# A change to a kernel

A Trainium2 kernel in raw Bass. Each change is traced through the code before it is run; then its result is given, and at the end why.

## The inputs

From the reference program:

~~~python
D_MODEL = 1024
BATCH = 1
SEQ = 256
DEPTH = 1
ATT_Q_HEADS = 8
ATT_KV_HEADS = 2
ATT_HEAD_DIM = 64
WINDOW = 128
ATT_BLOCK = 128
GLA_HEADS = 4
GLA_DK = 64
GLA_DV = 128
GLA_GATE_RANK = 16
GLA_GATE_NORMALIZER = 16.0
GLA_CHUNK = 64
N_EXPERTS = 32
TOP_K = 4
D_EXPERT = 1024
SWIGLU_LIMIT = 7.0
SWIGLU_ALPHA = 1.702
MOE_BLOCK = 128
NORM_EPS = 1e-6
ATT_WIDTH = ATT_Q_HEADS * ATT_HEAD_DIM
ATT_KV_WIDTH = ATT_KV_HEADS * ATT_HEAD_DIM
GLA_K_WIDTH = GLA_HEADS * GLA_DK
GLA_V_WIDTH = GLA_HEADS * GLA_DV
MIX_WIDTH = ATT_WIDTH + GLA_V_WIDTH
IN_SPLITS = (ATT_WIDTH, ATT_KV_WIDTH, ATT_KV_WIDTH, GLA_K_WIDTH, GLA_K_WIDTH, GLA_V_WIDTH, GLA_V_WIDTH, GLA_GATE_RANK)
IN_WIDTH = 2 * ATT_WIDTH + 2 * ATT_KV_WIDTH + 2 * GLA_K_WIDTH + 2 * GLA_V_WIDTH + GLA_GATE_RANK - ATT_WIDTH
HEAD_DIM = 64
NSA_HEADS = 4
NSA_W = NSA_HEADS * HEAD_DIM
NSA_CMP_LEN = 32
NSA_CMP_STRIDE = 16
NSA_CMP_HIDDEN = 256
NSA_SEL_BLOCK = 64
NSA_TOPN = 16
NSA_WINDOW = 512
MOBA_HEADS = 4
BIG = 1e9
def setup_inputs(seed=0):
    out = dict(first_inputs(seed))
    for name, value in second_inputs(seed + 1).items():
        if name != "x":
            out[name + "_2"] = value
    for name, value in third_inputs(seed + 2).items():
        if name != "x":
            out[name + "_3"] = value
    return out
def setup_inputs(seed=0):
    import zlib
    import numpy as np
    out = dict(_drawn_inputs(seed))
    spreads = {}
    factors = {'g_post_mix': 2.821,
     'g_post_ffn': 5.619,
     'sinks': 3.042,
     'b_mlp1': 4.62,
     'b_mlp2': 5.574,
     'c_3': 8.0,
     'w_ada_3': 8.0,
     'b_ada_3': 8.0,
     'norm1_3': 8.0,
     'norm2_3': 8.0,
     'w_in_3': 8.0,
     'w_ret_o_3': 8.0,
     'q_norm_3': 8.0,
     'kv_norm_3': 8.0,
     'w_uq_3': 8.0,
     'w_ukv_3': 8.0,
     'w_mla_o_3': 8.0,
     'w_out_3': 8.0,
     'w_grp_3': 8.0,
     'b_grp_3': 64.0,
     'w_exp_3': 8.0,
     'b_exp_3': 64.0,
     'w1_3': 8.0,
     'w3_3': 8.0,
     'w2_3': 8.0,
     'final_norm_3': 7.933}
    for name, (base, spread) in spreads.items():
        noise = np.random.default_rng([zlib.crc32(name.encode()), seed]).standard_normal(out[name].shape)
        drawn = base * np.exp(spread * noise) if base else spread * noise
        out[name] = __import__('jax').numpy.asarray(drawn.astype(out[name].dtype))
    for name, factor in factors.items():
        out[name] = (out[name] * factor).astype(out[name].dtype)
    return out
~~~

## The kernel

This version passes the check below. Parts that the changes do not touch are left out, as marked.

~~~python
from contextlib import ExitStack
import numpy as np
import concourse.bass as bass
from concourse import mybir
F32 = mybir.dt.float32
ALU = mybir.AluOpType
ACT = mybir.ActivationFunctionType
AX = mybir.AxisListType
P = 128
S = 256
NT = S // P
D = 1024
KT = D // P
E1, F1 = 32, 1024
# ... lines 15 to 20 left out
SLOTS = 3
SLAB = 4096
BANK = 512
# ... lines 24 to 26 left out
C1 = 32
STRIPS1 = 4
PASSES = E1 + TOP1 * S // C1
C3 = 32
JOBS = 4
QUADS = E3 // JOBS
# ... lines 33 to 36 left out
THROUGH, OF_PASS = 1, 1 + E1
END1 = OF_PASS + PASSES + 2
# ... lines 39 to 41 left out
WORK_COLUMNS = QUAD_OF + PASSES3 + 2
NIOTA = 96
BLK, PART = 16, 4
NBLK, NPART = S // BLK, BLK // PART
# ... lines 46 to 57 left out
    first, end, first_slab, release, product, slab = {}, {}, {}, [], 0, 0
# ... lines 59 to 65 left out
        end[name] = product
# ... lines 67 to 105 left out
GVSLOTS = 3
# ... lines 107 to 113 left out
def build(nc, I, out, rel_scratch):
    first, end, first_slab, release = product_plan()
    landed = landed_plan()
    with ExitStack() as ctx:
        def sb(name, shape):
            return ctx.enter_context(nc.sbuf_tensor(name, shape, F32))
        def sem(name):
            return ctx.enter_context(nc.semaphore(name))
        ring = sb("ring", [P, SLOTS, SLAB])
        X = sb("X", [P, NT, D])
        H = sb("H", [P, NT, D])
        HTY = sb("HTY", [P, SLAB])
# ... lines 126 to 134 stand in the diff
        decay = BIAS[:, 0:4, :]
        ropes = BIAS[:, 4:8, :]
        ident = sb("ident", [P, P])
        window = sb("window", [P, S])
        causal = sb("causal", [P, S])
        diag, same = sb("diag", [P, P]), sb("same", [P, P // BLK])
        heads2 = sb("heads2", [P, 2])
        ones = sb("ones", [P, S])
        tri = sb("tri", [P, P])
        work = ctx.enter_context(nc.sbuf_tensor("work", [P, WORK_COLUMNS], mybir.dt.int32))
# ... lines 145 to 149 left out
        stat = sb("stat", [P, 256])
        scr = sb("scr", [P, 13312])
        ps = ctx.enter_context(nc.psum_tensor("ps", [P, 8, BANK], F32))
        def shaped(v, shape):
            names = "abcd"[:len(shape)]
            if len(shape) == 1:
                return v
            return v.rearrange(f"p ({' '.join(names)}) -> p {' '.join(names)}",
                               **{k: s for k, s in zip(names, shape)})
        def carve(base, *shape):
# ... lines 160 to 165 stand in the diff
        conv_g, conv_b, hgrn_g = rows[:, 1024:1280], rows[:, 1280:1536], rows[:, 1536:1792]
        iota = rows[:, 1792:1792 + NIOTA]
        cvec = shaped(cols[:, 0:16], (2, KT))
        b_gate = cols[:, 16:18]
        conv_bias = cols[:, 18:20]
        tab = cols[0:33, 24:32]
        cmp_pe = shaped(cols[:, 32:64], (2, 16))
        csil = shaped(cols[:, 64:80], (2, KT))
# ... lines 174 to 179 left out
        onehot = Y[0:33, 1, BANK:2 * BANK]
        slab_landed = [sem(f"slab_landed{i}") for i in range(SLOTS)]
        product_ready, product_free = sem("product_ready"), sem("product_free")
# ... lines 183 to 189 stand in the diff
        x_landed, stored = sem("x_landed"), sem("stored")
        dve_step, act_step = sem("dve_step"), sem("act_step")
        var_ready, std_ready = sem("var_ready"), sem("std_ready")
        cond_ready, h1_ready, loglog_ready = (sem(n) for n in ("cond_ready", "h1_ready", "loglog_ready"))
        mix_ready, h2_ready, route_shift, route_exp, gates_ready = (sem(n) for n in (
# ... lines 195 to 205 stand in the diff
        m3_landed = [sem(f"m3_landed{i}") for i in range(6)]
        x1_ready, blocks_ready, conv_gated, conv_ready, convln_ready, keep_ready, log_ready = (sem(n) for n in (
            "x1_ready", "blocks_ready", "conv_gated", "conv_ready", "convln_ready", "keep_ready", "log_ready"))
        y2_ready, relu_ready, x2_ready, u1_ready, cq_ready, rope_ready = (sem(n) for n in (
            "y2_ready", "relu_ready", "x2_ready", "u1_ready", "cq_ready", "rope_ready"))
        ret_scores, ret_decayed, ret_out, ret_copied, ret_ready, mlarope_ready = (sem(n) for n in (
            "ret_scores", "ret_decayed", "ret_out", "ret_copied", "ret_ready", "mlarope_ready"))
        ret_gated, merge_ready, u2_ready, final_ready, mla_ready, convsilu_ready = (sem(n) for n in (
            "ret_gated", "merge_ready", "u2_ready", "final_ready", "mla_ready", "convsilu_ready"))
        att = {n: sem("att_" + n) for n in (
            "scores", "scores_read", "shift", "probs", "turned", "turned_copied", "out", "out_read", "sink")}
        lin = {n: sem("lin_" + n) for n in (
# ... lines 218 to 221 left out
        ada_bias = [scr[0:6 * D // P, col:col + P] for col in (6144, 5120)]
        ada_quarters = carve(6272, P), carve(5248, P)
        Q1, AV = carve(0, 4, S), carve(1024, NT, P)
# ... lines 225 to 244 stand in the diff
        LQ = carve(6400, 2, NBLK, BLK)
        GLA_AT = carve(12032, 4, S), carve(4608, 4, P)
        GLA_LD, HG_LD = carve(10496, 2, PART, S), carve(5376, 2, PART, S)
        flat_h = H.rearrange("p a d -> p (a d)")
        QS, LQS = shaped(flat_h[:, 0:768], (2, 3, 2, NBLK * PART)), shaped(flat_h[:, 768:1152], (2, 3, NBLK, PART))
        OFFS = shaped(flat_h[:, 1152:1280], (4, P // BLK, PART))
        KS = shaped(HTY[:, 0:1536], (3, 2, S))
# ... lines 252 to 344 left out
        def _(sp):
            at = [0]
            def slab():
                s = at[0]
                at[0] += 1
                if s >= SLOTS:
                    sp.wait_ge(product_ready, release[s - SLOTS])
                return s
            def load(s, dst, src):
                sp.dma_start(dst, src).then_inc(slab_landed[s % SLOTS], 16)
# ... lines 355 to 358 left out
            with nc.allow_non_contiguous_dma("short vectors"):
                for dst, src in ((cvec[:, 0, :], I["c"][0].rearrange("(p k) -> p k", k=KT)),
                                 (cvec[:, 1, :], I["c_3"][0].rearrange("(p k) -> p k", k=KT)),
                                 (ada_bias[0], I["b_ada"][0].rearrange("(n c) -> n c", c=P)), (ident[:, :], I["c_ident"])):
                    sp.dma_start(dst, src).then_inc(first_landed, 16)
            sp.dma_start(X[:, :, :], I["x"][0].rearrange("(a p) n -> p a n", p=P)).then_inc(x_landed, 16)
            def ada_view(ap):
                return ap.rearrange("(p k) n -> p k n", k=KT)
            wide = list(range(0, 6 * D + 1, BANK))
            column_slabs(I["w_ada"][0], wide[:5], ada_view)
# ... lines 369 to 394 stand in the diff
            for kv in range(2):
                s = slab()
                load(s, slot(s, 16, S), kpn(I["nsa_cmp_w1_2"][0, kv]))
# ... lines 398 to 412 left out
            for grp in range(2):
# ... lines 414 to 416 left out
                for half in range(2):
                    dst = shaped(ring[:, s % SLOTS, 2304:3072], (3, 4, 64))[:, :, :, 32 * half:32 * half + 32]
# ... lines 419 to 430 left out
            def expert_slab(e, j):
                if j < 4:
                    sp.dma_start(m3_slabs[j][:, 0], pkn(w1[e + j])).then_inc(m3_landed[j], 16)
                    sp.dma_start(m3_slabs[j][:, 1], pkn(w3e[e + j])).then_inc(m3_landed[j], 16)
                else:
                    sp.dma_start(m3_slabs[j].rearrange("p (e k) n -> p e k n", e=2), w2[bass.ds(e + 2 * (j - 4), 2)].rearrange("e (p k) n -> p e k n", p=P))\
                        .then_inc(m3_landed[j], 16)
            sp.wait_ge(product_ready, end["out3"])
            for j in range(3):
                expert_slab(0, j)
            sp.wait_ge(u2_ready, NT)
            expert_slab(0, 3)
            sp.wait_ge(product_ready, end["route3"])
            expert_slab(0, 4)
            expert_slab(0, 5)
            sp.wait_ge(m3["counted"], 1)
            with sp.Fori(1, QUADS) as q:
                through = sp.value_load(work[0:1, bass.ds(q + (THROUGH3 - 1), 1)], min_val=1, max_val=PASSES3)
                sp.wait_ge(m3["up"], through)
                for j in range(4):
                    expert_slab(4 * q, j)
                sp.wait_ge(m3["down"], through)
                for j in (4, 5):
                    expert_slab(4 * q, j)
            sp.wait_ge(final_ready, 1)
            sp.dma_start(out[0].rearrange("(a p) n -> p a n", p=P), H[:, :, :]).then_inc(stored, 16)
            sp.wait_ge(stored, 16)
        @block.gpsimd
        def _(pool):
            n = [0]
            def const(dst, src):
                n[0] += 1
                pool.dma_start(dst, src).then_inc(consts_landed, 16)
            def row(ap):
                return ap.partition_broadcast(P)
            def vector(v):
                if v >= GVSLOTS:
                    pool.wait_ge(vec_used, v - GVSLOTS + 1)
                name = VECTORS[v]
                src = I[name] if name == "final_norm_3" else I[name][0]
                pool.dma_start(GV[:, v % GVSLOTS, :], row(src)).then_inc(vec_landed[v % GVSLOTS], 16)
# ... lines 472 to 503 left out
            for i, (area, value) in enumerate(((tab[32:33, :], 1.0), (ones[:, :], 1.0), (BD[:, :, :, :], 0.0),
                                               (QD[:, :, :, :, :], 0.0), (KC[:, :, :], 0.0))):
                pool.memset(area, value).then_inc(zeros_ready, 1)
                pool.wait_ge(zeros_ready, i + 1)
            pool.wait_ge(rel_stored, 16)
            rs = rel_scratch
            pool.dma_start(BIASR, bass.AP(rs.tensor, 0, [[1, P], [BANK, 8], [1, S]])).then_inc(rel_landed, 16)
            with nc.allow_non_contiguous_dma("every sixteenth distance"):
                for t in range(NT):
                    for h in range(4):
# ... lines 514 to 538 stand in the diff
            pool.dma_start(convrow, I["conv_dw_w_2"][0]).then_inc(block2_params_landed, 16)
# ... lines 540 to 547 stand in the diff
            for v in range(8, 11):
                vector(v)
        @block.tensor
        def _(pe):
# ... lines 552 to 556 left out
            def close(mm):
                mm.then_inc(product_ready, 1)
# ... lines 559 to 565 left out
            def turn(src, ready=None):
# ... lines 567 to 688 left out
            def linear_attention(n, KDb, LDb, AT, v, dv):
# ... lines 690 to 705 left out
                for i in range(NBLK):
                    pe.wait_ge(lin["keys"], NBLK * n + i + 1)
# ... lines 708 to 730 left out
            pe.wait_ge(zeros_ready, 5)
# ... lines 732 to 773 left out
            pe.wait_ge(mix_ready, 1)
            turn(Y)
            pe.wait_ge(product_free, end["mix1T"])
            wide_by_tile("out1")
# ... lines 778 to 791 left out
            def start_sums():
# ... lines 793 to 795 left out
                mm.then_inc(m1["gates_turned"], 1)
                pe.wait_ge(m1["gates_read"], 1)
# ... lines 798 to 802 left out
            def gather(n):
                pe.wait_ge(m1["pick"], n + 1)
                if not (isinstance(n, int) and n == 0):
                    pe.wait_ge(m1["gather_read"], n)
                for a in range(NT):
                    for q in range(STRIPS1):
                        mm = pe.matmul(ps[C1 * q:C1 * (q + 1), 3, 0:S], PICK[:, a, :], H[:, a, S * q:S * (q + 1)],
                                       start=a == 0, stop=a == NT - 1)
                mm.then_inc(m1["gather"], 1)
            def turn_tokens(n):
                pe.wait_ge(m1["slots_read"], n + 1)
                for i in range(2):
                    mm = pe.transpose(ps[:, 3, P * i:P * (i + 1)], XS[:, i:S:2], ident[:, :])
                mm.then_inc(m1["turn_tokens"], 1)
            def back(n):
                pe.wait_ge(m1["pick_back"], n + 1)
                for a in range(NT):
# ... lines 820 to 862 stand in the diff
                    for half in range(2):
                        r = slice(2 * C1 * half, 2 * C1 * (half + 1))
                        mm = pe.matmul(sum_bank(a, half), GPT[r, P * a:P * (a + 1)], YS[r, :], start=False, stop=last,
                                       skip_group_check=True)
# ... lines 867 to 899 stand in the diff
            turn(X)
            b = bank()
            for c in range(2):
# ... lines 903 to 907 left out
            w = slot(s, KT, BANK)
# ... lines 909 to 973 left out
            pe.wait_ge(mix_ready, 2)
# ... lines 975 to 1087 left out
            def gather(n):
                pe.wait_ge(m3["pick"], n + 1)
                if not (isinstance(n, int) and n <= 1):
                    pe.wait_ge(m3["down_read"], n - 1)
                for half in range(2):
                    for k in range(4):
                        mm = mm_k(ps[:, 2 + half, P * k:P * (k + 1)], lambda a: H[:, a, 4 * half + k:D:KT],
                                  lambda a: PICK3[:, a, :], NT)
                    mm.then_inc(m3["gather"], 1)
            def up(n, q):
                pe.wait_ge(m3["gather_read"], 2 * n + 2)
                for j in range(4):
                    pe.wait_ge(m3_landed[j], 32 * q + 32)
                for k in range(KT):
                    for t in range(JOBS):
                        mm = pe.matmul(ps[32 * t:32 * (t + 1), 0, :].rearrange("p (x f) -> p x f", x=2),
                                       XG3[:, k, C3 * t:C3 * (t + 1)], m3_slabs[t][:, :, k, :], start=k == 0, stop=k == KT - 1)
                mm.then_inc(m3["up"], 1)
            def scatter(n, last=False):
                pe.wait_ge(m3["back_read"], n + 1)
                pe.wait_ge(m3["down_read"], n + 1)
                for a in range(NT):
                    for half in range(2):
                        mm = pe.matmul(sum_bank(a, half), PT3[:, P * a:P * (a + 1)], YS3[:, BANK * half:BANK * (half + 1)],
                                       start=False, stop=last, skip_group_check=True)
                if last:
                    mm.then_inc(m3["sum"], 1)
            def turn_hidden(n):
                pe.wait_ge(m3["hidden"], n + 1)
                for c in range(2):
                    mm = pe.transpose(ps[:, 1, P * c:P * (c + 1)], aS3[:, c:F3:2], ident[:, :])
                mm.then_inc(m3["turn"], 1)
            def back(n):
                pe.wait_ge(m3["pick_back"], n + 1)
                pe.wait_ge(m3["turn_read"], n + 1)
                for a in range(NT):
                    mm = pe.transpose(ps[:, 1, S + P * a:S + P * (a + 1)], PICKG3[:, a, :], ident[:, :])
                mm.then_inc(m3["back"], 1)
            def down(n, q):
# ... lines 1127 to 1147 left out
            n_passes = pe.value_load(work[0:1, COUNT3:COUNT3 + 1], min_val=QUADS, max_val=PASSES3)
# ... lines 1149 to 1152 left out
        def _(act):
# ... lines 1154 to 1156 left out
            def step(ins):
                ins.then_inc(act_step, 1)
                steps[0] += 1
                act.wait_ge(act_step, steps[0])
# ... lines 1161 to 1165 left out
            def read(dst, src, func=ACT.Copy, **kw):
                act.activation(dst, src, func, **kw).then_inc(product_free, 1)
# ... lines 1168 to 1228 left out
            def linear_attention(n, cum, KDb, dst, dv):
                act.wait_ge(lin["queries"], n + 1)
                for i in range(1, NBLK):
                    if i >= 2:
                        act.wait_ge(lin["keys_used"], NBLK * n + i - 1)
# ... lines 1234 to 1238 left out
                for a in range(NT):
                    act.activation(dst[:, a, :], ps[:, 4 + a, 0:4 * dv], ACT.Copy).then_inc(lin["read"], 1)
            def log_sigmoid_part(dst, src):
                step(act.activation(dst, src, ACT.Abs))
                step(act.activation(dst, dst, ACT.Exp, scale=-1.0))
                act.activation(dst, dst, ACT.Ln, bias=1.0).then_inc(loglog_ready, 1)
# ... lines 1245 to 1289 left out
            act.activation(LX[:, :, :], LX[:, :, :], ACT.Exp).then_inc(route_exp, 1)
            read(MASKED[:, :], product()[:, 0:3 * E1])
            def slots(n):
                act.wait_ge(m1["gather"], n + 1)
                act.activation(XS, ps[:, 3, 0:S], ACT.Copy).then_inc(m1["slots_read"], 1)
            def gathered(n):
                if not (isinstance(n, int) and n == 0):
                    act.wait_ge(m1["up"], n)
                act.wait_ge(m1["turn_tokens"], n + 1)
                act.activation(XG.rearrange("p (q i) c -> p i q c", i=2), ps[:, 3, 0:S].rearrange("p (i q c) -> p i q c", i=2, q=STRIPS1),
                               ACT.Copy).then_inc(m1["gather_read"], 1)
            def way_back(n):
                act.wait_ge(m1["back"], n + 1)
                act.activation(GPT, ps[:, 2, S:2 * S], ACT.Copy).then_inc(m1["back_read"], 1)
            def gate(n):
                act.wait_ge(m1["glu"], n + 1)
                act.activation(sig, glu, ACT.Sigmoid, scale=1.702).then_inc(m1["sig"], 1)
            def turned_hidden(n):
                act.wait_ge(m1["turn"], n + 1)
# ... lines 1309 to 1337 stand in the diff
                    .then_inc(m1["sum_read"], 1)
            root(2)
            turned()
# ... lines 1341 to 1346 stand in the diff
            b = two(product(), 76)
            act.activation(GN[:, :, :], b[:, :, 64:76], ACT.Sigmoid)
            read(VW[:, :, :], b[:, :, 0:64])
            read(QM[:, :, :], two(product()))
# ... lines 1351 to 1408 left out
            for h in range(4):
                act.wait_ge(ret_out, h + 1)
                act.activation(Y[:, :, S * h:S * (h + 1)], two(ps[:, 6 + h % 2, :]), ACT.Copy).then_inc(ret_copied, 1)
# ... lines 1412 to 1438 left out
            def gathered(n):
                for half in range(2):
                    act.wait_ge(m3["gather"], 2 * n + half + 1)
                    act.activation(XG3[:, 4 * half:4 * half + 4, :], ps[:, 2 + half, :].rearrange("p (k c) -> p k c", k=4),
                                   ACT.Copy).then_inc(m3["gather_read"], 1)
            def gate(n):
                act.wait_ge(m3["up"], n + 1)
                act.activation(sil3, ps[:, 0, 0:F3], ACT.Silu).then_inc(m3["sil"], 1)
            def turned_hidden(n):
                act.wait_ge(m3["turn"], n + 1)
                act.activation(hT3[:, :, :], two(ps[:, 1, :], P), ACT.Copy).then_inc(m3["turn_read"], 1)
            def way_back(n):
                act.wait_ge(m3["back"], n + 1)
                act.activation(PT3, ps[:, 1, S:2 * S], ACT.Copy).then_inc(m3["back_read"], 1)
            def outputs(n):
                act.wait_ge(m3["down"], n + 1)
                act.activation(YS3.rearrange("p (c n) -> p c n", c=2), ps[:, 2:4, :], ACT.Copy).then_inc(m3["down_read"], 1)
# ... lines 1456 to 1463 left out
            act.wait_ge(m3["listed"], 1)
            n_passes = act.value_load(work[0:1, COUNT3:COUNT3 + 1], min_val=QUADS, max_val=PASSES3)
# ... lines 1466 to 1473 left out
        def _(dve):
# ... lines 1475 to 1477 left out
            def step(ins):
                ins.then_inc(dve_step, 1)
                steps[0] += 1
                dve.wait_ge(dve_step, steps[0])
            def tell(ins, signal, value):
                ins.then_inc(signal, 1)
                dve.wait_ge(signal, value)
            def vector(ahead=0):
                v = vectors[0] + ahead
                dve.wait_ge(vec_landed[v % GVSLOTS], 16 * (v // GVSLOTS + 1))
                return GV[:, v % GVSLOTS, :]
# ... lines 1489 to 1580 left out
            def finish(u):
# ... lines 1582 to 1595 left out
                dst = Y[:, t, at:at + 4 * width].rearrange("p (h d) -> p h d", h=4)
# ... lines 1597 to 1660 left out
            def linear_attention(n, q, k, LQb, KDb, AT):
# ... lines 1662 to 1674 left out
                dve.sem_inc(lin["keys"], 1)
                for i in range(1, NBLK):
                    dve.wait_ge(lin["kexp"], (NBLK - 1) * n + i)
                    kd = KDb[:, i % 2, :, 0:BLK * i]
                    dve.tensor_tensor(kd, kd, k[:, :, 0:BLK * i], ALU.mult).then_inc(lin["keys"], 1)
                dve.wait_ge(lin["keys_used"], NBLK * (n + 1))
# ... lines 1681 to 1720 left out
            dve.wait_ge(zeros_ready, 5)
# ... lines 1722 to 1737 left out
            for a in range(NT):
                dve.wait_ge(product_free, end["out1"] - 2 * (NT - 1 - a))
# ... lines 1740 to 1742 left out
            dve.wait_ge(product_free, end["route1"])
# ... lines 1744 to 1766 left out
            step(dve.tensor_scalar(EPLACE, EPLACE, -far, None, ALU.add))
            step(dve.tensor_copy(rcur.unsqueeze(2), EPLACE[:, :, 0:1]))
            picked(0)
            through = WORK[:, THROUGH:THROUGH + E1]
            shape = [P, E1, S // C1]
            step(dve.tensor_scalar(ESTEPS, iota[:, 0:S // C1], float(C1), None, ALU.mult))
            step(dve.tensor_tensor(EMORE, count.unsqueeze(2).to_broadcast(shape), ESTEPS.unsqueeze(1).to_broadcast(shape), ALU.is_gt))
            step(dve.tensor_reduce(EPASS, EMORE, AX.X, ALU.add))
            step(dve.tensor_scalar(EPASS, EPASS, 1.0, None, ALU.max))
# ... lines 1776 to 1788 stand in the diff
            step(dve.reciprocal(moment[:, 2:2 + NT], moment[:, 0:NT]))
            tell(dve.tensor_tensor(GT[:, :, :], GT[:, :, :], moment[:, 2:2 + NT].unsqueeze(2).to_broadcast([P, NT, E1]),
                                   ALU.mult), gates_ready, 1)
            step(dve.tensor_copy(gcur.unsqueeze(2), GT[:, :, 0:1]))
            def activation(n, astep):
                dve.wait_ge(m1["up"], n + 1)
                tell(dve.tensor_scalar(glu, ps[:, 0, 0:BANK:2], 7.0, None, ALU.min), m1["glu"], n + 1)
                tell(dve.tensor_scalar(lin1, ps[:, 0, 1:BANK:2], 7.0, -7.0, ALU.min, ALU.max), m1["up_read"], n + 1)
# ... lines 1797 to 1806 stand in the diff
            def expert_pass(n):
                own = [0]
                def astep(ins):
# ... lines 1810 to 1812 left out
                dve.wait_ge(m1["gather"], n + 1)
                if not (isinstance(n, int) and n == 0):
                    dve.wait_ge(m1["back"], n)
# ... lines 1816 to 1820 left out
            n_passes = dve.value_load(work[0:1, 0:1], min_val=E1, max_val=PASSES)
# ... lines 1822 to 1825 left out
            dve.sem_inc(x1_ready, 1)
# ... lines 1827 to 1880 left out
            add_layer_norm(H, (end["out2"] - 2, end["out2"]), lambda a: dve.sem_inc(y2_ready, 1))
# ... lines 1882 to 1939 left out
            dve.sem_inc(mla_ready, 1)
# ... lines 1941 to 2002 left out
            tell(dve.tensor_copy(work[:, COUNT3:QUAD_OF], WORK3[:, 0:1 + QUADS]), m3["counted"], 1)
            number = iota[:, 0:PASSES3 + 2]
            shape = [P, PASSES3 + 2, QUADS]
            ended = through3.unsqueeze(1).to_broadcast(shape)
# ... lines 2007 to 2009 left out
            tell(dve.tensor_copy(work[:, QUAD_OF:], WORK3[:, 1 + QUADS:]), m3["listed"], 1)
# ... lines 2011 to 2024 left out
            def quad_of(n):
                return dve.value_load(work[0:1, n + QUAD_OF:n + QUAD_OF + 1] if isinstance(n, int) else work[0:1, bass.ds(n + QUAD_OF, 1)],
                                      min_val=0, max_val=QUADS - 1)
# ... lines 2028 to 2036 left out
                tell(dve.tensor_tensor(aS3, ps[:, 0, F3:2 * F3], sil3, ALU.mult), m3["hidden"], n + 1)
# ... lines 2038 to 2043 left out
            n_passes = dve.value_load(work[0:1, COUNT3:COUNT3 + 1], min_val=QUADS, max_val=PASSES3)
# ... lines 2045 to 2073 left out
~~~

## The check

Each version is built for the chip and then run in the instruction-level simulator with its race detector on. The run must end, and the outputs must be finite and agree with the reference within bounds. A version can fail by a data race, a semaphore race, a deadlock, NaN or inf, wrong values, a read of memory that it has not written, or a refusal by the build. The simulator fills memory that was never written with NaN and refuses most reads of bytes that still belong to an earlier tile.

## Change 1, to the kernel above

~~~diff
--- before.py
+++ after.py
@@ -126,9 +126,10 @@
         HT = HTY[:, 0:KT * S].rearrange("p (k s) -> p k s", k=KT)
         Y = HTY[:, KT * S:].rearrange("p (a d) -> p a d", a=NT)
         MOD = sb("MOD", [P, 6, D])
-        GV = sb("GV", [P, GVSLOTS, D])
-        BD = sb("BD", [P, 4, 2, S])
-        QD = sb("QD", [P, 2, NBLK, 2, BLK])
+        spare = sb("spare", [P, GVSLOTS * D + 12 * S])
+        GV = spare[:, 0:GVSLOTS * D].rearrange("p (v d) -> p v d", v=GVSLOTS)
+        BD = spare[:, GVSLOTS * D:GVSLOTS * D + 8 * S].rearrange("p (g h s) -> p g h s", g=4, h=2)
+        QD = spare[:, GVSLOTS * D + 8 * S:].rearrange("p (c b h i) -> p c b h i", c=2, b=NBLK, h=2)
         KC = sb("KC", [P, 2, NCMP])
         BIAS = sb("BIAS", [P, 8, S])
         BIASC = sb("BIASC", [P, NT, 4, NCMP])
@@ -160,6 +161,10 @@
             n = int(np.prod(shape))
             assert base + n <= 13312, (base, shape)
             return shaped(scr[:, base:base + n], shape)
+        def borrow(base, *shape):
+            n = int(np.prod(shape))
+            assert D <= base and base + n <= GVSLOTS * D + 12 * S, (base, shape)
+            return shaped(spare[:, base:base + n], shape)
         b_router, b_route3 = rows[:, 0:32], rows[:, 32:68]
         qn_row, kvn_row = rows[:, 128:512], rows[:, 512:768]
         gla_norm, sinks = rows[:, 768:896], rows[:, 896:904]
@@ -183,7 +188,7 @@
         consts_landed, first_landed = sem("consts_landed"), sem("first_landed")
         vec_landed = [sem(f"vec_landed{i}") for i in range(GVSLOTS)]
         vec_used = sem("vec_used")
-        zeros_ready = sem("zeros_ready")
+        zeros_ready, zeros_again = sem("zeros_ready"), sem("zeros_again")
         rel_stored, rel_landed = sem("rel_stored"), sem("rel_landed")
         moe1_params_landed = sem("moe1_params_landed")
         block2_params_landed, tables_landed = sem("block2_params"), sem("tables")
@@ -195,11 +200,13 @@
             "mix_ready", "h2_ready", "route_shift", "route_exp", "gates_ready"))
         m1 = {n: sem("m1_" + n) for n in (
             "counted", "listed", "masked", "pick", "pick_back", "gather", "slots_read", "turn_tokens", "gather_read", "back", "back_read",
-            "up", "up_read", "glu", "sig", "hidden", "turn", "turn_read", "gates_turned", "gates_read", "down_begun", "down", "down_read",
+            "up", "up_read", "glu", "sig", "hidden", "turn", "turn_read", "gates_turned", "gates_read", "down_read",
             "scatter", "sum", "sum_read", "step")}
-        m1_slab_used = [sem(f"m1_slab_used{j}") for j in range(3)]
+        m1_slab_used = [sem(f"m1_slab_used{j}") for j in range(6)]
+        m1_moved = [sem(f"m1_moved{j}") for j in range(2)]
         m1_landed = [sem(f"m1_landed{i}") for i in range(6)]
         m1_row_landed = sem("m1_row_landed")
+        m1_first_landed = [sem(f"m1_first_landed{j}") for j in range(2)]
         m3 = {n: sem("m3_" + n) for n in (
             "counted", "listed", "masked", "pick", "pick_back", "gather", "gather_read", "up", "sil", "hidden", "turn",
             "turn_read", "down", "down_read", "back", "back_read", "sum", "sum_read", "step")}
@@ -225,20 +232,21 @@
         GQ, GK = carve(1280, 2, S), carve(1792, 2, S)
         GVV, GG = carve(2304, NT, BANK), carve(3328, NT, BANK)
         GA, GZ, GL, CUM = carve(4352, S), carve(4608, 2, S), carve(5120, 2, S), carve(5632, 2, S)
-        b1row = scr[:, 0:BANK]
-        XG, XS, GPT = carve(512, KT, C1), carve(768, S), carve(1024, S)
-        PICK, PICKG = carve(1280, NT, C1), carve(1344, NT, STRIPS1, C1)
-        glu, lin1, sig, aS = carve(1600, S), carve(1856, S), carve(2112, S), carve(2368, S)
-        aT, YS = carve(2624, 2, P), carve(2880, BANK)
-        GT, EPLACE, MASK = carve(5248, NT, E1), carve(5312, NT, E1), carve(5376, NT, E1)
-        MASKED, LX = carve(5440, 3 * E1), carve(5536, NT, E1)
-        LOGITS1, CHOSEN1, TOPL = carve(5600, NT, 4 + E1), carve(5672, NT, 4 + E1), carve(5744, NT, 8)
-        rcur, gcur = carve(5760, NT), carve(5762, NT)
-        EPASS, ESTEPS, EMORE = carve(5764, E1), carve(5796, S // C1), carve(3392, E1, S // C1)
-        OFFSET1, START1, PASSED1 = carve(3648, PASSES + 2), carve(3714, PASSES + 2), carve(7084, PASSES + 2, E1)
-        WORK = carve(3780, END1)
-        gatesT = scr[0:E1, 5804:6060]
-        b2row = scr[0:E1, 6060:7084]
+        XG, XS, GPT = carve(0, KT, C1), carve(256, S), carve(512, S)
+        aT = carve(768, 2, P)
+        m1_arrivals = [carve(1024 + SLAB * j, 2, 2 * F1) for j in range(2)]
+        b1row, YS = borrow(1024, BANK), borrow(1536, BANK)
+        glu, lin1, sig, aS = borrow(2048, S), borrow(2304, S), borrow(2560, S), borrow(2816, S)
+        PASSED1, EMORE = borrow(1536, PASSES // 2 + 1, E1), borrow(1536, E1, S // C1)
+        PICK, PICKG = borrow(3072, NT, C1), borrow(3136, NT, STRIPS1, C1)
+        GT, EPLACE, MASK = borrow(3392, NT, E1), borrow(3456, NT, E1), borrow(3520, NT, E1)
+        MASKED, LX = borrow(3584, 3 * E1), borrow(3680, NT, E1)
+        LOGITS1, CHOSEN1, TOPL = borrow(3744, NT, 4 + E1), borrow(3816, NT, 4 + E1), borrow(3888, NT, 8)
+        rcur, gcur = borrow(3904, NT), borrow(3906, NT)
+        EPASS, ESTEPS, START1 = borrow(3908, E1), borrow(3940, S // C1), borrow(3948, E1)
+        OFFSET1, WORK = borrow(3980, PASSES + 2), borrow(4046, END1)
+        gatesT = spare[0:E1, 4160:4416]
+        b2row = spare[0:E1, 4416:5440]
         m1_slabs = [shaped(ring[:, j, :], (2, 2 * F1)) for j in range(3)] + [
             MOD[:, 1:5, :].rearrange("p (k m) d -> p k (m d)", k=2), shaped(HTY[:, :], (4, D)), carve(9216, 4, D)]
         GLA_KD = carve(10496, 2, 2, S)
@@ -369,26 +377,48 @@
             column_slabs(I["w_in"][0], [0, 512, 1024, 1536, 2048, 2320])
             column_slabs(I["w_ada"][0], wide[4:], ada_view)
             column_slabs(I["w_out"][0], [0, 512, 1024])
-            def expert_slab(e, j):
-                sp.dma_start(m1_slabs[j], I["w_mlp1"][0][e][2 * P * j:2 * P * (j + 1), :].rearrange("(p k) n -> p k n", p=P)).then_inc(m1_landed[j], 16)
+            def expert_slab(e, j, dst=None):
+                if j < 4:
+                    src = I["w_mlp1"][0][e][2 * P * j:2 * P * (j + 1), :].rearrange("(p k) n -> p k n", p=P)
+                    sp.dma_start(m1_slabs[j] if dst is None else dst, src).then_inc(m1_landed[j], 16)
+                else:
+                    sp.dma_start(m1_slabs[j].rearrange("p (t k) n -> p t k n", t=2),
+                                 I["w_mlp2"][0][e][BANK * (j - 4):BANK * (j - 3), :].rearrange("(t p k) n -> p t k n", t=2, p=P))\
+                        .then_inc(m1_landed[j], 16)
             def expert_row(e):
                 sp.dma_start(b1row[0:P:32, :], I["b_mlp1"][0][bass.ds(e, 1), :].rearrange("e (c n) -> (e c) n", c=4))\
                     .then_inc(m1_row_landed, 16)
-            sp.wait_ge(product_ready, end["out1"])
-            for j in range(3):
-                expert_slab(0, j)
-            sp.wait_ge(h2_ready, NT)
-            expert_slab(0, 3)
-            expert_row(0)
-            sp.wait_ge(m1["counted"], 1)
-            with sp.Fori(1, E1) as e:
+            def next_expert(e, begin):
                 through = sp.value_load(work[0:1, bass.ds(e + (THROUGH - 1), 1)], min_val=1, max_val=PASSES)
-                for j in range(3):
+                for j in (2, 3):
                     sp.wait_ge(m1_slab_used[j], through)
                     expert_slab(e, j)
                 sp.wait_ge(m1["up"], through)
-                expert_slab(e, 3)
                 expert_row(e)
+                for j in (4, 5):
+                    sp.wait_ge(m1_slab_used[j], through)
+                    expert_slab(e, j)
+                if begin:
+                    for j in range(2):
+                        sp.wait_ge(m1_moved[j], e + 1)
+                        expert_slab(e + 1, j, m1_arrivals[j])
+            sp.wait_ge(mix_ready, 1)
+            expert_slab(0, 5)
+            for j in range(2):
+                expert_slab(1, j, m1_arrivals[j])
+            expert_row(0)
+            sp.wait_ge(product_ready, end["out1"])
+            for j in range(2):
+                sp.dma_start(m1_slabs[j], I["w_mlp1"][0][0][2 * P * j:2 * P * (j + 1), :].rearrange("(p k) n -> p k n", p=P)).then_inc(m1_first_landed[j], 16)
+            expert_slab(0, 2)
+            sp.wait_ge(h2_ready, NT)
+            expert_slab(0, 3)
+            sp.wait_ge(product_ready, end["route1"])
+            expert_slab(0, 4)
+            sp.wait_ge(m1["counted"], 1)
+            with sp.Fori(1, E1 - 1) as e:
+                next_expert(e, True)
+            next_expert(E1 - 1, False)
             n_passes = sp.value_load(work[0:1, 0:1], min_val=E1, max_val=PASSES)
             sp.wait_ge(m1["up"], n_passes)
             column_slabs(I["w_in_2"][0], [0, 512, 908, 1420, 1932, 2444, 2956])
@@ -514,25 +544,18 @@
                         pool.dma_start(BIASCR[:, t, h, :], bass.AP(rs.tensor, 159 - P * t + BANK * h, [[1, P], [16, NCMP]]))\
                             .then_inc(rel_landed, 16)
             vector(3)
-            def expert_slab(e, j):
-                pool.dma_start(m1_slabs[j].rearrange("p (t k) n -> p t k n", t=2),
-                               I["w_mlp2"][0][e][BANK * (j - 4):BANK * (j - 3), :].rearrange("(t p k) n -> p t k n", t=2, p=P))\
-                    .then_inc(m1_landed[j], 16)
-            pool.wait_ge(mix_ready, 1)
-            expert_slab(0, 5)
             pool.wait_ge(h2_ready, NT)
             pool.dma_start(b2row, I["b_mlp2"][0]).then_inc(moe1_params_landed, 16)
-            vector(4)
-            vector(5)
-            pool.wait_ge(product_ready, end["route1"])
-            expert_slab(0, 4)
+            for j in range(2):
+                pool.wait_ge(m1_first_landed[j], 16)
+                pool.sem_inc(m1_moved[j], 1)
             pool.wait_ge(m1["counted"], 1)
             with pool.Fori(1, E1) as e:
                 through = pool.value_load(work[0:1, bass.ds(e + (THROUGH - 1), 1)], min_val=1, max_val=PASSES)
-                pool.wait_ge(m1["down_begun"], through)
-                expert_slab(e, 4)
-                pool.wait_ge(m1["down"], through)
-                expert_slab(e, 5)
+                for j in range(2):
+                    pool.wait_ge(m1_landed[j], 16 * e)
+                    pool.wait_ge(m1_slab_used[j], through)
+                    pool.tensor_copy(m1_slabs[j], m1_arrivals[j]).then_inc(m1_moved[j], 1)
             pool.wait_ge(m1["sum"], 1)
             pool.dma_start(cw2, I["nsa_cmp_w2_2"][0].rearrange("a (c p) n -> p a c n", p=P)).then_inc(block2_params_landed, 16)
             pool.dma_start(pww, kpn(I["conv_pw_w_2"][0])).then_inc(block2_params_landed, 16)
@@ -540,8 +563,10 @@
             for kv in range(2):
                 pool.dma_start(cmp_b1[kv], I["nsa_cmp_b1_2"][0][kv:kv + 1, :]).then_inc(block2_params_landed, 16)
             pool.dma_start(ada_bias[1], I["b_ada_3"][0].rearrange("(n c) -> n c", c=P)).then_inc(block2_params_landed, 16)
-            vector(6)
-            vector(7)
+            for area in (BD, QD):
+                pool.memset(area, 0.0).then_inc(zeros_again, 1)
+            for v in range(4, 8):
+                vector(v)
             pool.wait_ge(mix_ready, 2)
             pool.dma_start(decay, I["c_decay"].rearrange("p (h s) -> p h s", h=4)).then_inc(tables_landed, 16)
             pool.dma_start(ropes, I["c_ropes"].rearrange("p (h s) -> p h s", h=4)).then_inc(tables_landed, 16)
@@ -820,43 +845,44 @@
                     mm = pe.transpose(ps[:, 2, S + P * a:S + P * (a + 1)], PICKG[:, a, :, :].rearrange("p t c -> p (t c)"),
                                       ident[:, :])
                 mm.then_inc(m1["back"], 1)
-            def up(n, b, e):
-                if b == 0 and not (isinstance(n, int) and n == 0):
+            def up(n, e):
+                if not (isinstance(n, int) and n == 0):
                     pe.wait_ge(m1["up_read"], n)
-                for j in (2 * b, 2 * b + 1):
-                    if j == 3:
-                        pe.wait_ge(m1_row_landed, 16 * e + 16)
-                    pe.wait_ge(m1_landed[j], 16 * e + 16)
+                for j in range(4):
+                    if j < 2:
+                        pe.wait_ge(m1_moved[j], e + 1)
+                    else:
+                        if j == 3:
+                            pe.wait_ge(m1_row_landed, 16 * e + 16)
+                        pe.wait_ge(m1_landed[j], 16 * e + 16)
                     for i in range(2):
                         for c in range(STRIPS1):
                             mm = pe.matmul(ps[C1 * c:C1 * (c + 1), 0, :], XG[:, 2 * j + i, :],
                                            m1_slabs[j][:, i, BANK * c:BANK * (c + 1)], start=j + i == 0, stop=False)
-                    if j < 3:
-                        mm.then_inc(m1_slab_used[j], 1)
-                if b == 1:
-                    for c in range(STRIPS1):
-                        mm = pe.matmul(ps[C1 * c:C1 * (c + 1), 0, :], ones[32 * c:32 * c + 1, 0:C1], b1row[32 * c:32 * c + 1, :],
-                                       start=False, stop=True)
-                    mm.then_inc(m1["up"], 1)
+                    mm.then_inc(m1_slab_used[j], 1)
+                for c in range(STRIPS1):
+                    mm = pe.matmul(ps[C1 * c:C1 * (c + 1), 0, :], ones[32 * c:32 * c + 1, 0:C1], b1row[32 * c:32 * c + 1, :],
+                                   start=False, stop=True)
+                mm.then_inc(m1["up"], 1)
             def turn_hidden(n):
                 pe.wait_ge(m1["hidden"], n + 1)
                 pe.wait_ge(m1["back_read"], n + 1)
                 for i in range(2):
                     mm = pe.transpose(ps[:, 2, P * i:P * (i + 1)], aS[:, i:S:2], ident[:, :])
                 mm.then_inc(m1["turn"], 1)
-            def down(n, e):
-                pe.wait_ge(m1["turn_read"], n + 1)
-                for j in (4, 5):
-                    pe.wait_ge(m1_landed[j], 16 * e + 16)
-                    for i in range(2):
-                        for t in range(2):
-                            c = 2 * (j - 4) + t
-                            for half in range(2):
-                                r = 2 * C1 * half + C1 * t
-                                mm = pe.matmul(ps[r:r + C1, 1, :], aT[:, i, C1 * c:C1 * (c + 1)],
-                                               m1_slabs[j][:, 2 * t + i, BANK * half:BANK * (half + 1)],
-                                               start=j + i == 4, stop=j + i == 6)
-                    mm.then_inc(m1["down_begun" if j == 4 else "down"], 1)
+            def down(n, e, j):
+                if j == 4:
+                    pe.wait_ge(m1["turn_read"], n + 1)
+                pe.wait_ge(m1_landed[j], 16 * e + 16)
+                for i in range(2):
+                    for t in range(2):
+                        c = 2 * (j - 4) + t
+                        for half in range(2):
+                            r = 2 * C1 * half + C1 * t
+                            mm = pe.matmul(ps[r:r + C1, 1, :], aT[:, i, C1 * c:C1 * (c + 1)],
+                                           m1_slabs[j][:, 2 * t + i, BANK * half:BANK * (half + 1)],
+                                           start=j + i == 4, stop=j + i == 6)
+                mm.then_inc(m1_slab_used[j], 1)
             def scatter(n, last=False):
                 pe.wait_ge(m1["down_read"], n + 1)
                 for a in range(NT):
@@ -867,33 +893,28 @@
                 mm.then_inc(m1["sum" if last else "scatter"], 1)
             def expert_of(n):
                 return pe.value_load(work[0:1, bass.ds(n + OF_PASS, 1)], min_val=0, max_val=E1 - 1)
-            def expert_pass(n, e, e_before):
+            def expert_pass(n, e):
                 pe.wait_ge(m1["gather_read"], n + 1)
-                up(n, 0, e)
-                turn_hidden(n - 1)
+                up(n, e)
+                if isinstance(n, int):
+                    start_sums()
+                else:
+                    scatter(n - 1)
+                back(n)
+                turn_hidden(n)
                 gather(n + 1)
-                down(n - 1, e_before)
+                down(n, e, 4)
                 turn_tokens(n + 1)
-                up(n, 1, e)
-                scatter(n - 1)
-                back(n)
+                down(n, e, 5)
             pe.sem_inc(m1["scatter"], 1)
             pe.wait_ge(product_free, end["rank1"])
             gather(0)
             turn_tokens(0)
-            pe.wait_ge(m1["gather_read"], 1)
-            up(0, 0, 0)
-            up(0, 1, 0)
-            start_sums()
-            gather(1)
-            turn_tokens(1)
-            back(0)
+            expert_pass(0, 0)
             pe.wait_ge(m1["listed"], 1)
             n_passes = pe.value_load(work[0:1, 0:1], min_val=E1, max_val=PASSES)
             with pe.Fori(1, n_passes) as n:
-                expert_pass(n, expert_of(n), expert_of(n - 1))
-            turn_hidden(n_passes - 1)
-            down(n_passes - 1, expert_of(n_passes - 1))
+                expert_pass(n, expert_of(n))
             scatter(n_passes - 1, last=True)
             pe.wait_ge(x1_ready, 1)
             pe.wait_ge(block2_params_landed, 96)
@@ -1309,29 +1330,27 @@
                 act.activation(aT, two(ps[:, 2, :], P), ACT.Copy).then_inc(m1["turn_read"], 1)
             def outputs(n):
                 act.wait_ge(m1["scatter"], n + 1)
-                act.wait_ge(m1["down"], n + 1)
+                act.wait_ge(m1_slab_used[5], n + 1)
                 act.activation(YS, ps[:, 1, :], ACT.Copy).then_inc(m1["down_read"], 1)
             def expert_pass(n):
-                turned_hidden(n - 1)
+                gate(n)
+                if isinstance(n, int):
+                    gates_back()
+                way_back(n)
+                turned_hidden(n)
                 slots(n + 1)
-                outputs(n - 1)
                 gathered(n + 1)
-                gate(n)
-                way_back(n)
+                outputs(n)
+            def gates_back():
+                act.wait_ge(m1["gates_turned"], 1)
+                act.activation(gatesT, ps[0:E1, 7, 0:S], ACT.Copy).then_inc(m1["gates_read"], 1)
             slots(0)
             gathered(0)
-            gate(0)
-            act.wait_ge(m1["gates_turned"], 1)
-            act.activation(gatesT, ps[0:E1, 7, 0:S], ACT.Copy).then_inc(m1["gates_read"], 1)
-            slots(1)
-            gathered(1)
-            way_back(0)
+            expert_pass(0)
             act.wait_ge(m1["listed"], 1)
             n_passes = act.value_load(work[0:1, 0:1], min_val=E1, max_val=PASSES)
             with act.Fori(1, n_passes) as n:
                 expert_pass(n)
-            turned_hidden(n_passes - 1)
-            outputs(n_passes - 1)
             act.wait_ge(m1["sum"], 1)
             for a in range(NT):
                 act.activation(Y[:, a, :].rearrange("p (c n) -> p c n", c=2), ps[:, 4 + 2 * a:6 + 2 * a, :], ACT.Copy)\
@@ -1341,6 +1360,7 @@
             read(convw[:, :, 0:CONVW], two(product(), 32)[:, :, 0:CONVW])
             read(Q2[:, :, :], two(product()))
             read(KCT[:, :, :], two(product()))
+            act.wait_ge(zeros_again, 2)
             diagonal(product(), 0, 1)
             read(VS[:, :, :], two(product(), 64))
             diagonal(product(), 1, 1)
@@ -1776,13 +1796,16 @@
             step(dve.tensor_tensor_scan(through, ones[:, 0:E1], EPASS, 0.0, ALU.mult, ALU.add))
             step(dve.tensor_copy(WORK[:, 0:1], through[:, E1 - 1:]))
             tell(dve.tensor_copy(work[:, 0:OF_PASS], WORK[:, 0:OF_PASS]), m1["counted"], 1)
-            number = iota[:, 0:PASSES + 2]
-            shape = [P, PASSES + 2, E1]
+            half = PASSES // 2 + 1
+            shape = [P, half, E1]
             ended = through.unsqueeze(1).to_broadcast(shape)
-            step(dve.tensor_tensor(PASSED1, ended, number.unsqueeze(2).to_broadcast(shape), ALU.is_le))
-            step(dve.tensor_reduce(WORK[:, OF_PASS:], PASSED1, AX.X, ALU.add))
-            step(dve.tensor_scalar(WORK[:, OF_PASS:], WORK[:, OF_PASS:], E1 - 1.0, None, ALU.min))
-            tell(dve.tensor_copy(work[:, OF_PASS:END1], WORK[:, OF_PASS:]), m1["listed"], 1)
+            listed = WORK[:, OF_PASS:]
+            for i in range(2):
+                number = iota[:, half * i:half * (i + 1)].unsqueeze(2).to_broadcast(shape)
+                step(dve.tensor_tensor(PASSED1, ended, number, ALU.is_le))
+                step(dve.tensor_reduce(listed[:, half * i:half * (i + 1)], PASSED1, AX.X, ALU.add))
+            step(dve.tensor_scalar(listed, listed, E1 - 1.0, None, ALU.min))
+            tell(dve.tensor_copy(work[:, OF_PASS:END1], listed), m1["listed"], 1)
             dve.wait_ge(route_exp, 1)
             step(dve.tensor_tensor(GT[:, :, :], MASK[:, :, :], LX[:, :, :], ALU.mult))
             step(dve.tensor_reduce(moment[:, 0:NT], GT[:, :, :], AX.X, ALU.add))
@@ -1797,10 +1820,9 @@
                 dve.wait_ge(m1["sig"], n + 1)
                 astep(dve.tensor_tensor(sig, sig, glu, ALU.mult))
                 tell(dve.scalar_tensor_tensor(aS, lin1, 1.0, sig, ALU.add, ALU.mult), m1["hidden"], n + 1)
-            step(dve.tensor_tensor(PASSED1, PASSED1, ended, ALU.mult))
-            step(dve.tensor_reduce(START1, PASSED1, AX.X, ALU.max))
-            step(dve.tensor_tensor(OFFSET1, number, START1, ALU.subtract))
-            step(dve.tensor_scalar(OFFSET1, OFFSET1, float(C1), None, ALU.mult))
+            step(dve.tensor_tensor(START1, through, EPASS, ALU.subtract))
+            step(dve.scalar_tensor_tensor(EPLACE, START1.unsqueeze(1).to_broadcast([P, NT, E1]), float(C1), EPLACE, ALU.mult, ALU.add))
+            step(dve.tensor_scalar(OFFSET1, iota[:, 0:PASSES + 2], float(C1), None, ALU.mult))
             def expert_of(n):
                 return dve.value_load(work[0:1, n + OF_PASS:n + OF_PASS + 1] if isinstance(n, int) else work[0:1, bass.ds(n + OF_PASS, 1)],
                                       min_val=0, max_val=E1 - 1)
~~~

### Trace

1. Hunks in order.
 - GV, BD and QD become views of `spare` [P, 6144].
 - `borrow` is added, based at 1024 or above.
 - Semaphores: `zeros_again`, `m1_slab_used` 3→6, `m1_moved`, `m1_first_landed` added; `down_begun` and `down` removed.
 - MoE buffers are moved; `m1_arrivals` sits at scr 1024..9216.
 - SP takes over all expert slabs and an early first load.
 - Pool copies arrivals into ring slots 0 and 1, re-zeroes BD and QD, and loads vectors 4..7 after the sum.
 - PE and ACT run each pass unpipelined (banks 0, 1, 2, 3).
 - ACT waits for `zeros_again`.
 - DVE builds the pass list in two halves and folds START1 into EPLACE.

2. Layout of `spare`. GV is 0..3072, BD 3072..5120 (4·2·256), QD 5120..6144 (2·16·2·16 = 1024). The total is unchanged, since the three tensors held the same columns. With PASSES = 64 (taking TOP1 as the input's TOP_K = 4), OFFSET1 is 3980..4046, WORK is 4046..4145, gatesT 4160..4416, b2row 4416..5440. TOPL ends at 3904, EPASS at 3940, ESTEPS at 3948, START1 at 3980. No small buffer overlaps its neighbour. PASSED1 is 1536..2592, over YS, glu, lin1 and part of sig; it is dead before any of these is written, because DVE itself starts the activation that leads to them.

3. Two-half list. `half` = 33, so shapes are [P, 33, 32] and the columns are 0..32 and 33..65, 66 in all = PASSES + 2. iota has 96. Each instruction is a `step`, so PASSED1 is reduced before it is rewritten.

4. Offsets. Formerly the offset was 32·(n − start); now EPLACE gains 32·start and OFFSET1 = 32·n. The difference is the same. rcur was copied for expert 0, where start = through − EPASS = 0, so the early copy stays right. The operands are SBUF fp32 with a stride-0 broadcast, and the in-place write has the same pattern as its input.

5. Arrival counts. Expert 1 lands in `m1_arrivals` with `m1_landed[j]` = 16; Pool at e = 1 waits 16·1. `m1_moved` is 1 after `sem_inc` and e + 1 after copy e. SP at e = 1 waits for 2, then loads expert 2 (32). At e = 30 it loads expert 31 (16·31); Pool at e = 31 waits for that; the peeled `next_expert(E1 - 1, False)` loads no more. Each slot has one DMA in flight per semaphore, as the Trainium skill's DMA page asks. PE waits `m1_moved[j]` ≥ e + 1, and Pool waits `m1_slab_used[j]` ≥ through before overwriting. This closes.

6. Could the pass order deadlock? PE pass 0: up, start_sums, back, turn_hidden, gather(1), down 4, turn_tokens(1), down 5. ACT: gate, gates_back, way_back, turned_hidden, slots(1), gathered(1), outputs(0). gates_back waits for PE after up; turn_tokens(1) needs slots, which needs gather(1); both come earlier on PE. gathered(1) wants `up` ≥ 1, met. outputs(0) wants `scatter` ≥ 1, the initial increment. In pass n, scatter(n−1) makes it n + 1, matching outputs(n). DVE waits for gather n + 1 and back n, both issued in earlier passes. No cycle shows; the middle of DVE's pass is left out.

7. PSUM across engines. Bank 2: back(n), read by way_back, then turn_hidden waits `back_read`; the next back follows down(n), which waited `turn_read`. Bank 1: outputs(n) is awaited by scatter(n) before down(n+1). Bank 3: gather(n+1) waits `gather_read` ≥ n + 1, turn_tokens waits `slots_read`. Bank 0: up waits `up_read`. All guarded.

8. End of the MoE. Pool waits `m1["sum"]`, then memsets BD and QD and loads GV slots 1 and 2. The borrowed readers (YS, b1row, gatesT, b2row among them) are on PE in or before the last scatter, and DVE's and ACT's pass work feeds it. ACT waits `zeros_again` ≥ 2 before `diagonal`. The QD writers are left out. vector(4) wants `vec_used` ≥ 2 and vector(7) ≥ 5, as before.

9. Start of the MoE: who holds the borrowed bytes at the first write? `b1row` = borrow(1024, 512) is spare 1024..1536, the first half of GV slot 1. Slot 1 holds VECTORS[1] until vector(4). The new SP order is `sp.wait_ge(mix_ready, 1)`, slab 5, two arrivals, `expert_row(0)`, and only then `sp.wait_ge(product_ready, end["out1"])`. Formerly the row went to scr 0..512 and followed `sp.wait_ge(h2_ready, NT)`.

10. When is slot 1 last read? The VECTORS list and the DVE reads are left out. The printed evidence: Pool formerly issued vector(4), the next owner of slot 1, only after h2_ready, and guarded it with `vec_used` ≥ 2. Eleven vectors with four before block 2 fit pre-mix, post-mix, pre-ffn and post-ffn gains; `g_post_mix` and `g_post_ffn` exist as inputs. Slot 1 would then be the post-mix gain, applied by DVE after `dve.wait_ge(product_free, end["out1"] - 2 * (NT - 1 - a))`, well after mix_ready.

11. Does anything order the row's DMA after that read? SP waits only for `mix_ready` ≥ 1, with no `vec_used` and no `h2_ready`. `turn(Y)` and out1 start from that same signal. So the DMA writes partitions 0, 32, 64 and 96, columns 1024..1536, while DVE may not yet have read the gain there. If the gain is instead folded into MOD before the mix, the read is earlier and the write is safe; the unseen lines decide.

12. The other borrowed writes are later: b2row waits h2_ready; glu, PICK and the rest come with the routing or after it. The arrivals at scr 1024..9216 also start at mix_ready; whether the out1 norm or the ada bias at 6144 still uses scr is in unseen lines. That is a second early write, while the old code wrote only 9216..13312 then.

13. Weighing. Counts, banks and list arithmetic hold. The one access whose guard was weakened is `expert_row(0)` into GV slot 1 under `mix_ready` alone. The likely order of vectors puts a DVE read of slot 1 after out1, unordered with this DMA. The forecast is a data race, with the fold noted in step 11 as the chief way to a pass.

Verdict before the run: it fails with a data race (chance of passing: 36 in 100).

### Result

The version failed with a data race.

~~~text
RaceCondition: Single-core race (core 0)
WRITE(spare) without proper synchronization with prior op READ(spare) which is DVE instruction #150, but this WRITE is only synchronized with DVE instructions through #149. The current op is SDMA packets on HWDGE queue of SP (qSPDynamicHW) engines 0,1,2,3 (#27 on engine 0).
Prior Instruction I-6283 : DVE TensorTensor wait:S[vec_landed1]>=16 out=[dt.float32@MOD_set+2048:[[6144, 128], [1, 1024]]] in=[dt.float32@MOD_set+2048:[[6144, 128], [1, 1024]], dt.float32@spare_set+1024:[[6144, 128], [1, 1024]]] op=AluOpType.mult  update:S[vec_used]++1
Current Instruction I-96 :  SP DMACopy out=[dt.float32@spare_set+1024:[[196608, 4], [1, 512]]] in=[dt.float32@in_b_mlp1_set:[[512, 4], [1, 512]]] queue=qSPDynamicHW mode=Copy oob_is_err=True cce_op=AluOpType.bypass single_packet=False ant_dge_precooked=False  update:S[m1_row_landed]+=16
~~~

## Trying a fix

Step 11 found it: `expert_row(0)` (I-96) writes spare+1024 ordered only through DVE #149, while #150 (I-6283) multiplies MOD by slot 1 and raises `vec_used`. SP needs `vec_used` ≥ 2, Pool's guard for `vector(4)`. Other printed borrowed writes start after `h2_ready` or routing.

~~~diff
--- before.py
+++ after.py
@@ -407,4 +407,5 @@
             for j in range(2):
                 expert_slab(1, j, m1_arrivals[j])
+            sp.wait_ge(vec_used, 2)
             expert_row(0)
             sp.wait_ge(product_ready, end["out1"])
~~~

I-6283 raises `vec_used` when its read completes, likely as the second count, so the row's DMA then follows it. The wait precedes only loads for the experts; the `w_out` slabs are already issued, so out1 can proceed and no deadlock shows. The main risk is a fault hidden behind this one: the arrivals at scr 1024..9216 begin at `mix_ready`, and left-out DVE lines may still use those columns. The QD writers are unseen too. Chance of passing: 73 in 100.

The patched version passed the check.

The run confirms that `vec_used` ≥ 2 orders the row's DMA after the gain's read; it was not run on a chip. This cures the fault, with the row still issued before SP's wait for out1, but gives up its start at `mix_ready` alone. "The wait precedes only loads for the experts" is too narrow: SP issues the `w_in_2` slabs behind it too. Below `sp.wait_ge(h2_ready, NT)`, the row's place before the change, likely serves as well.

## Why change 1 failed

The deciding rule is on the Trainium skill's architecture page: engines are independent, and unsynchronised access to shared memory is a real hazard. Before change 1 the row lay in `scr[:, 0:BANK]`, bytes that it shared with `Q1` but not with a gain, and followed `sp.wait_ge(h2_ready, NT)`. A chip could read `b_mlp1` values as gains in those four partitions; whether timing makes it happen is not run.

The trace in hindsight. Steps 9 and 11 decided it, naming the write, the slot and the missing wait.

Step 1 goes too far with "unpipelined": pass n still issues `scatter(n - 1)` and `gather(n + 1)`.

Step 8 is incomplete: "loads GV slots 1 and 2". Vectors 4 to 7 modulo `GVSLOTS` = 3 go to slots 1, 2, 0 and 1.

Step 10 guessed the reader from left-out lines. It has DVE apply the gain after the out1 wait, "well after mix_ready"; the message shows a multiplication into `MOD`, the first DVE instruction that SP's waits do not cover. Step 11's doubt is settled: the gain is folded into `MOD`, yet not in time to be covered by SP's wait.

Step 13's "The one access whose guard was weakened" passes over step 12's arrivals, which also write early. They remain under `mix_ready` in the patched version, which the checker accepted.

To carry over. When a buffer is moved into borrowed bytes or its first load is hoisted, find the last reads and writes of those bytes and check that what the load waits for comes after them, directly or through other engines. A signal raised before such an access does not, even if the earlier owner's reload was guarded by a use count.
